# A change to a kernel

A Trainium2 kernel in raw Bass. Each change is traced through the code before it is run; then its result is given, and at the end why.

## The inputs

From the reference program:

~~~python
D_MODEL = 2048
BATCH = 1
SEQ = 256
DEPTH = 2
DEC_BATCH = 1
DEC_SEQ = 64
PAST_LEN = 128
CHUNK = 64
N_META = 16
ROPE_THETA = 10000.0
EPS = 1e-6
Q_BLOCK = 128
N_AB = (DEPTH + 1) // 2
N_CD = DEPTH // 2
A_HEADS = 8
A_KV_HEADS = 2
A_HEAD_DIM = D_MODEL // 2 // A_HEADS
IDX_HEADS = 16
IDX_DIM = 64
TOPK_MAX = 256
B_HEADS = 8
B_Q_RANK = D_MODEL // 4
B_KV_RANK = D_MODEL // 8
B_NOPE = 128
B_ROPE = 64
B_V = D_MODEL // 2 // B_HEADS
C_WIDTH = D_MODEL // 2
C_BLOCKS = 8
C_BLOCK = C_WIDTH // C_BLOCKS
CONV_W = 4
RG_C = 8.0
D_HEADS = 4
D_KDIM = D_MODEL // 2 // D_HEADS
D_VDIM = 256
D_FF = 4 * D_MODEL
AB_SPLITS = [A_HEADS * A_HEAD_DIM, A_KV_HEADS * A_HEAD_DIM, A_KV_HEADS * A_HEAD_DIM,
             IDX_HEADS * IDX_DIM, IDX_DIM, IDX_HEADS, B_Q_RANK, B_KV_RANK, B_ROPE]
AB_IN = sum(AB_SPLITS)
AB_OUT = A_HEADS * A_HEAD_DIM + B_HEADS * B_V
CD_SPLITS = [C_WIDTH, C_WIDTH, D_HEADS * D_KDIM, D_HEADS * D_KDIM, D_HEADS * D_VDIM, D_HEADS * D_VDIM]
~~~

The reference program's inputs, by name, type and shape:

~~~text
x_prompt: float32 [1, 256, 2048]
x_sample: float32 [1, 64, 2048]
cache_a_k: float32 [1, 1, 128, 2, 128]
cache_a_v: float32 [1, 1, 128, 2, 128]
cache_a_kidx: float32 [1, 1, 128, 64]
cache_b_latent: float32 [1, 1, 128, 256]
cache_b_krope: float32 [1, 1, 128, 64]
state_c_conv: float32 [1, 1, 3, 1024]
state_c_h: float32 [1, 1, 1024]
state_d_s: float32 [1, 1, 4, 256, 256]
meta_tokens: float32 [16, 2048]
norm_mix: float32 [2, 2048]
norm_mlp: float32 [2, 2048]
ab_w_in: float32 [1, 2048, 3472]
ab_w_out: float32 [1, 2048, 2048]
a_q_norm: float32 [1, 128]
a_k_norm: float32 [1, 128]
b_q_lat_norm: float32 [1, 512]
b_w_uq: float32 [1, 512, 1536]
b_kv_lat_norm: float32 [1, 256]
b_w_ukv: float32 [1, 256, 2048]
b_qn_norm: float32 [1, 128]
b_qr_norm: float32 [1, 64]
b_kn_norm: float32 [1, 128]
b_kr_norm: float32 [1, 64]
cd_w_in: float32 [1, 2048, 6144]
cd_w_out: float32 [1, 2048, 2048]
c_conv_w: float32 [1, 4, 1024]
c_conv_b: float32 [1, 1024]
c_gate_a_w: float32 [1, 8, 128, 128]
c_gate_a_b: float32 [1, 1024]
c_gate_x_w: float32 [1, 8, 128, 128]
c_gate_x_b: float32 [1, 1024]
c_lambda: float32 [1, 1024]
d_out_norm: float32 [1, 256]
mlp_w_up: float32 [2, 2048, 8192]
mlp_w_down: float32 [2, 8192, 2048]
~~~

## The kernel

This version passes the check below. Parts that the changes do not touch are left out, as marked.

~~~python
from contextlib import ExitStack
import numpy as np
import concourse.bass as bass
from concourse import mybir
F32 = mybir.dt.float32
F32R = mybir.dt.float32r
ACT = mybir.ActivationFunctionType
ALU = mybir.AluOpType
P = 128
D = 2048
KT = D // P
NS_TOK, NMETA, SEQ = 64, 16, 256
TP = NMETA + SEQ
T = NS_TOK + TP
# ... lines 15 to 18 left out
UNIT = 1024
CU = 8
NR = 4
U_ABIN, N_ABIN = 0, 7
# ... lines 23 to 25 left out
U_ABOUT = U_V + 2
U_MLP0 = U_ABOUT + 4 * CU
U_CDIN, N_CDIN = U_MLP0 + 32 * CU, 12
GATE_CHUNKS, GATE_AT = (2, 3, 4, 5), 6
U_CDOUT = U_CDIN + N_CDIN * CU + len(GATE_CHUNKS)
U_MLP1 = U_CDOUT + 4 * CU
N_UNITS = U_MLP1 + 32 * CU
G_ABIN = 0
G_ABOUT = G_ABIN + N_ABIN
G_MLP0 = G_ABOUT + 4
G_CDIN = G_MLP0 + 32
G_CDOUT = G_CDIN + N_CDIN
G_MLP1 = G_CDOUT + 4
# ... lines 39 to 53 left out
GAIN = {}
# ... lines 55 to 59 left out
    GAIN[_name] = _n
    _n += _w
NGAIN = _n
# ... lines 63 to 67 left out
class Chain:
    def __init__(self, eng, sem):
        self.eng, self.sem, self.n = eng, sem, 0
# ... lines 71 to 74 left out
    def need(self, n):
        self.eng.wait_ge(self.sem, n)
    def link(self, ins):
        self.need(self.mark(ins))
def build(nc, x_in, wstream, gains_in, cst_in, tabs_in, adm_in, ret_in, decq_in,
# ... lines 80 to 82 left out
    with ctx:
        def sem(name):
            return ctx.enter_context(nc.semaphore(name))
# ... lines 86 to 92 left out
        def place(name, shape, offset, dt=F32):
            size = int(np.prod(shape[1:])) * 4
            assert offset % 32 == 0 and offset + size <= end, (name, offset, size, end)
            return nc.alloc_sbuf_tensor_at(name, shape, dt, offset=offset)
        TB = T * 4
        x = keep("x", [P, KT, T])
        stage = keep("stage", [P, NR, UNIT])
        w_hi = keep("w_hi", [P, NR, UNIT], F32R)
        w_lo = keep("w_lo", [P, NR, UNIT], F32R)
# ... lines 102 to 104 left out
        rstd = keep("rstd", [P, T])
        gains = keep("gains", [P, NGAIN])
# ... lines 107 to 110 left out
        sp8 = keep("sp8", [P, 2, 8])
        spt = keep("spt", [P, 4, 8])
        hlast = keep("hlast", [P, 8, 2])
        clast = keep("clast", [P, 8, 2, 3])
        cstate = keep("cstate", [P, 8, 3])
# ... lines 116 to 121 stand in the diff
        mol = place("mol", [P, KT, T], A + KT * TB, F32R)
        qlath = place("qlath", [P, 4, T], A, F32R)
        qlatl = place("qlatl", [P, 4, T], A + KT * TB, F32R)
        lath = place("lath", [P, 2, KEYS], A + 8 * TB, F32R)
        latl = place("latl", [P, 2, KEYS], A + 8 * TB + 2 * KEYS * 4, F32R)
        sdq = place("sdq", [P, T], A + 14 * TB)
        sqq = place("sqq", [P, 12, T], A + 20 * TB)
        rbq = place("rbq", [P, 4, T], A + 24 * TB)
        sdk = place("sdk", [P, KEYS], A + 28 * TB)
        B = A + 2 * KT * TB
# ... lines 132 to 137 stand in the diff
        adm = place("adm", [P, SEG[3]], C2)
        C3 = C2 + SEG[3] * 4
        lat = place("lat", [P, 2, KEYS], C3)
        W = C3 + 2 * KEYS * 4
# ... lines 142 to 147 left out
        sdr = place("sdr", [P, T], W + 3 * SEG[3] * 4 + 4 * TB)
# ... lines 149 to 163 left out
        ssq = place("ssq", [P, 4, T], W)
# ... lines 165 to 185 left out
        s0 = place("s0", [P, 2, 4, 256], B)
        so = place("so", [P, 4, 2, 256], B + 8192)
        qd = place("qd", [P, 2, 2, NS_TOK], B + 16384)
        osq = place("osq", [P, 2, T], B + 17408)
        osd = place("osd", [P, T], B + 17408 + 2 * TB)
        PS = ctx.enter_context(nc.psum_tensor("PS", [P, 8, 512], F32))
        def gcol(name, i=0, rows=slice(0, P)):
            c = GAIN[name] + i
            return gains[rows, c:c + 1]
        stage_full = [sem(f"stage_full{i}") for i in range(NR)]
        hi_ready = sem("hi_ready")
# ... lines 197 to 204 stand in the diff
        xh_ready, xl_ready = sem("xh_ready"), sem("xl_ready")
        ssq_ready, ssum_done, rms_ready = sem("ssq_ready"), sem("ssum_done"), sem("rms_ready")
        dchain, pchain = sem("dchain"), sem("pchain")
# ... lines 208 to 239 left out
        sp_exp, sp_abs, sp_ready = sem("sp_exp"), sem("sp_abs"), sem("sp_ready")
# ... lines 241 to 253 left out
        def halves(k):
            cs = (ALL, LIVE)[k // 2]
            t0 = (DK, DQ)[k // 2] + 4 * (k % 2)
            v = z2[:, t0:t0 + 4, :].rearrange("p (h e) t -> p h e t", e=2)
            cosb, sinb = (tab[:, i, cs].unsqueeze(1).to_broadcast([P, 2, cs.stop - cs.start]) for i in range(2))
# ... lines 259 to 265 stand in the diff
                 (slice(NMETA + NS_TOK, T),) * 2)
        CD_COLS = [ALL, ALL, LIVE, LIVE, ALL, ALL, LIVE, LIVE, ALL, ALL, LIVE, LIVE]
        def SB(n):
            return 4 * (1 - NORM_G[n] % 2) + 3
# ... lines 270 to 286 stand in the diff
            for u in range(N_UNITS // NR * NR, N_UNITS):
                sp.wait_ge(lo_ready, u - NR + 1)
                sp.dma_start(stage[:, u % NR, :], wstream[u]).then_inc(stage_full[u % NR], 16)
        @block.scalar
        def _(act):
            def split(u, i=None, per=0):
                s = u % NR
                act.wait_ge(stage_full[s], at(i, 16 * per // NR, 16 * (u // NR + 1)))
                if u >= NR:
                    act.wait_ge(unit_done, at(i, per, u - NR + 1))
                act.activation(w_hi[:, s, :], stage[:, s, :], ACT.Copy).then_inc(hi_ready, 1)
# ... lines 298 to 304 left out
            def norm_tiles(n, t0, t1):
                for t in range(t0, t1):
                    for src, dst in MOVES if n == 2 else ((COLS[n],) * 2,):
                        e = act.activation(xh[:, t, dst], x[:, t, src], ACT.Copy, scale=gcol("norm", 16 * n + t))
                    e.then_inc(xh_ready, 1)
            def norm_ahead(n):
                def f(k):
                    if k == NR:
                        act.wait_ge(evac, X_FINAL[n] - 1)
# ... lines 314 to 316 left out
            def norm_rest(n):
                act.wait_ge(evac, X_FINAL[n])
                norm_tiles(n, 12, KT)
            def rms(n):
                def f():
                    act.wait_ge(ssum_done, n + 1)
                    act.activation(rstd[:, COLS[n]], PS[:, SB(n), COLS[n]], ACT.Sqrt, scale=1.0 / D,
                                   bias=gcol("eps")).then_inc(rms_ready, 1)
                return f
            def attend(g0, h0, sb):
                pb, ob = 4 - sb, 6 - sb
                for s in range(8 + 3):
# ... lines 329 to 336 left out
                    if 2 <= s < 10:
# ... lines 338 to 341 left out
                        act.activation(pta[:, g % 2], PS[:, pb, :].rearrange("p (a b) -> p a b", a=4),
                                       ACT.Copy).then_inc(pta_ready, 1)
                    if s >= 3:
                        g = g0 + s - 3
                        act.wait_ge(o_psum, g + 1)
                        act.activation(moh[:, h0 + s - 3, :], PS[:, ob + g % 2, 0:T],
                                       ACT.Copy).then_inc(moh_ready, 1)
            def mlp(n, u_mlp, g_mlp, L, whole, ahead=None):
                cs = COLS[n]
                def body(f):
                    for c in range(4):
                        step(u_mlp + CU * c, f, 64, hook=rms(n) if whole and c == 0 else None)
                        g = 16 * L + c
                        act.wait_ge(evac, at(f, 8, g_mlp + c + 1))
                        if not (whole and c == 0 and L == 0):
                            act.wait_ge(hl_ready, at(f, 4, g))
                        act.activation(mt2[:, :, cs], mt1[:, :, cs], ACT.Square).then_inc(hsq_done, 1)
                        act.wait_ge(hsq_done, at(f, 4, g + 1))
                        act.activation(hh[:, 4 * c:4 * c + 4, cs], mt2[:, :, cs], ACT.Copy).then_inc(hh_ready, 1)
                    for c in range(4):
                        step(u_mlp + 32 + CU * c, f, 64, each=ahead if c == 3 else None)
                return body
            def mlp_last(u_mlp, g_mlp, L):
                f = 3
                cs = LIVE
                for c in range(4):
                    step(u_mlp + 64 * f + CU * c)
                    g = 16 * L + 4 * f + c
                    act.wait_ge(evac, g_mlp + 8 * f + c + 1)
                    act.wait_ge(hl_ready, g)
                    act.activation(mt2[:, :, cs], mt1[:, :, cs], ACT.Square).then_inc(hsq_done, 1)
                    act.wait_ge(hsq_done, g + 1)
                    act.activation(hh[:, 4 * c:4 * c + 4, cs], mt2[:, :, cs], ACT.Copy).then_inc(hh_ready, 1)
                for c in range(4):
                    step(u_mlp + 64 * f + 32 + CU * c, last=c == 3)
# ... lines 377 to 406 stand in the diff
                for n, (gc, k) in enumerate(IDX_AT):
                    if (g, j) == (gc, k + 4):
                        for h in (2 * n, 2 * n + 1):
# ... lines 410 to 413 left out
                            act.activation(rt[:, h % 2, 0:416], PS[:, b, 0:416], ACT.Relu, scale=1.0 / 32)
                            act.activation(rt[:, h % 2, 416:752], PS[:, b + 1, 0:336], ACT.Relu,
                                           scale=1.0 / 32).then_inc(relu_ready, 1)
                if g == 4 and j == 9:
                    act.wait_ge(evac, 4)
                    act.wait_ge(qi_turned, 2)
                    act.activation(sqm[:, 0:2, :], zt[:, CKV:CKV + 2, :], ACT.Square).then_inc(latsq, 1)
                if g == 4 and j == 10:
                    act.wait_ge(latms, 1)
                    act.activation(sdm[:, 0, :], PS[:, 7, 0:T], ACT.Sqrt, scale=1.0 / 256,
                                   bias=gcol("eps")).then_inc(latsd, 1)
                    act.wait_ge(va_psum, 1)
                    act.activation(vA[:, 2:4, :], PS[:, 5, :].rearrange("p (a b) -> p a b", a=2), ACT.Copy)
                    act.activation(vA[0:80, 1, :], PS[0:80, 6, 0:256], ACT.Copy).then_inc(tok_copied, 1)
                if g == 5 and j == 4:
                    act.wait_ge(evac, 5)
                    act.activation(sqm[:], zt[:, CQ:CQ + 4, :], ACT.Square).then_inc(latsq, 1)
                if g == 5 and j == 7:
                    act.wait_ge(latms, 2)
                    act.activation(sdm[:, 1, :], PS[:, 0, 0:T], ACT.Sqrt, scale=1.0 / 512,
                                   bias=gcol("eps")).then_inc(latsd, 1)
                if (g, j) in ((6, 4), (7, 3)):
                    if g == 6:
                        act.wait_ge(idx_added, 16)
                    act.wait_ge(evac, g)
                    act.activation(sq4[:], zt4[:, g - 1], ACT.Square).then_inc(qa_sq, 1)
                if g == 6 and j == 5:
                    act.wait_ge(lat_ready, 2)
                    act.wait_ge(past_in, 80)
                    act.activation(qlath[:], zt[:, CQ:CQ + 4, :], ACT.Copy).then_inc(lath_ready, 1)
                if g == 6 and j == 11:
                    act.activation(lath[:], lat[:], ACT.Copy).then_inc(lath_ready, 1)
                if (g, j) in ((6, 6), (7, 5)):
                    act.wait_ge(qa_ms, g - 5)
                    act.activation(sdr[0:8], PS[0:8, 4 * (1 - g % 2), 0:T], ACT.Sqrt,
                                   bias=gcol("eps", rows=slice(0, 8))).then_inc(qa_sd, 1)
# ... lines 450 to 457 stand in the diff
                split(U_UQ + 4 + k)
                ab_piece(7, 4 + k)
                if k % 2:
                    c = k // 2
                    act.wait_ge(qkv_evac, c + 1)
                    act.activation(sqq[:, 4 * c:4 * c + 4], qb[:, 4 * c:4 * c + 4, :], ACT.Square).then_inc(qb_sq, 1)
            act.wait_ge(qb_ms, 1)
# ... lines 465 to 470 stand in the diff
                    act.wait_ge(out_s, 64)
                k4 = kn[:, 4 * c:4 * c + 4, :]
                act.activation(k4, PS[:, 0:4, 0:KEYS], ACT.Copy).then_inc(kn_raw, 1)
                act.wait_ge(kn_raw, c + 1)
                act.activation(sqk[:, c], k4, ACT.Square).then_inc(kn_sq, 1)
                split(U_KN + 4 + c)
            for c in range(2):
                act.wait_ge(unit_done, U_V + c + 1)
                dst = vB[:, :, 512 * c:512 * c + 512]
                act.activation(dst[0:80, 1, :], PS[0:80, 1, :], ACT.Copy)
                act.activation(dst[:, 0, :], PS[:, 0, :], ACT.Copy)
                act.activation(dst[:, 2:4, :], PS[:, 2:4, :], ACT.Copy).then_inc(qkv_evac, 1)
# ... lines 483 to 496 left out
            def gate_piece(c, j):
                g = c - 2
                if 0 <= g < 4:
                    if j == 4:
                        act.wait_ge(evac, G_CDIN + 1 + g // 2)
# ... lines 502 to 510 left out
                        act.activation(cxp[:, :, 6 + NS_TOK + NMETA:], src[:, :, NMETA + NS_TOK:],
                                       ACT.Copy).then_inc(cx_copied, 1)
# ... lines 513 to 515 left out
                    if j == 10:
# ... lines 517 to 520 left out
                        for n in range(4):
                            dst, bias = (rg, "ga_b") if n < 2 else (ig, "gx_b")
# ... lines 523 to 525 left out
                if 0 <= g < 4:
                    if j == 5:
                        act.wait_ge(gate_ready, 4 * g + 4)
                        act.wait_ge(sp_ready, 2)
                        for n in range(2):
                            act.activation(av[:, n, :], rg[:, n, :], ACT.Exp,
                                           scale=sp8[:, 1, 2 * g + n:2 * g + n + 1]).then_inc(exp_ready, 1)
                        for n in range(2):
                            act.activation(tv[:, n, :], rg[:, n, :], ACT.Tanh,
                                           scale=sp8[:, 0, 2 * g + n:2 * g + n + 1]).then_inc(tanh_ready, 1)
# ... lines 536 to 545 left out
                if c == 6 and j == 11:
                    act.activation(t1[:, 4:8, LIVE], t1[:, 4:8, LIVE], ACT.Sigmoid,
                                   scale=2 * 0.7978845608028654).then_inc(gelu_sig, 1)
# ... lines 549 to 577 left out
            for h in range(4):
# ... lines 579 to 588 left out
                act.activation(osd[:, LIVE], PS[:, 0, LIVE], ACT.Sqrt, scale=1.0 / 256,
                               bias=gcol("eps")).then_inc(osd_ready, 1)
# ... lines 591 to 606 left out
        def _(dve):
# ... lines 608 to 622 left out
            def norm_tiles(n, t0, t1):
                for t in range(t0, t1):
                    dve.wait_ge(xh_ready, 16 * n + t + 1)
                    for src, dst in MOVES if n == 2 else ((COLS[n],) * 2,):
                        e = dve.scalar_tensor_tensor(xl[:, t, dst], x[:, t, src], gcol("norm", 16 * n + t),
                                                     xh[:, t, dst].bitcast(F32), ALU.mult, ALU.subtract)
                    e.then_inc(xl_ready, 1)
# ... lines 630 to 637 left out
            def rms(n):
                dve.wait_ge(rms_ready, n + 1)
                ch.link(dve.reciprocal(rstd[:, COLS[n]], rstd[:, COLS[n]]))
# ... lines 641 to 652 left out
            def attend(g0, h0, bias, scale, sb):
                pb, ob = 4 - sb, 6 - sb
                for s in range(8 + 3):
# ... lines 656 to 686 left out
                    if s >= 3:
                        g = g0 + s - 3
                        dve.wait_ge(moh_ready, g + 1)
                        dve.tensor_tensor(mol[:, h0 + s - 3, :], PS[:, ob + g % 2, 0:T],
                                          moh[:, h0 + s - 3, :].bitcast(F32),
                                          ALU.subtract).then_inc(mol_ready, 1)
            def take_up(u0, g, c, f, whole, L, cs):
                dve.wait_ge(unit_done, at(f, 64, u0 + CU))
                if not (whole and c == 0 and L == 0):
                    dve.wait_ge(hh_ready, at(f, 4, 16 * L + c))
                dve.scalar_tensor_tensor(mt1[:, :, cs], banks(g, cs), 0.0,
                                         rstd[:, cs].unsqueeze(1).to_broadcast([P, 4, cs.stop - cs.start]),
                                         ALU.max, ALU.mult).then_inc(evac, 1)
            def low_h(c, f, L, cs):
                dve.wait_ge(hh_ready, at(f, 4, 16 * L + c + 1))
                dve.tensor_tensor(hl[:, 4 * c:4 * c + 4, cs], mt2[:, :, cs], hh[:, 4 * c:4 * c + 4, cs].bitcast(F32),
                                  ALU.subtract).then_inc(hl_ready, 1)
            def mlp(n, u_mlp, g_mlp, L, whole, last=False, ahead=None):
                cs = COLS[n]
                def body(f):
                    for c in range(4):
                        def take():
                            if whole and c == 0:
                                rms(n)
                            take_up(u_mlp + CU * c, g_mlp + c, c, f, whole, L, cs)
                        step(u_mlp + CU * c, take, f, 64)
                        low_h(c, f, L, cs)
                    for c in range(4):
                        step(u_mlp + 32 + CU * c,
# ... lines 716 to 742 stand in the diff
                a, b = (slice(0, 64), slice(64, P)) if side == 0 else (slice(64, P), slice(0, 64))
                n = q.shape[1]
                tb = tab[a, k + 1, :].unsqueeze(1).to_broadcast([64, n, T])
                if gain is None:
                    return ch.mark(dve.tensor_tensor(out[b], q[a], tb, ALU.mult))
# ... lines 748 to 762 stand in the diff
                        ch.link(dve.scalar_tensor_tensor(kk_, zt[:, KK, :], gcol("kk"), tab[:, 2, :], ALU.mult,
# ... lines 764 to 773 stand in the diff
                        ch.link(dve.tensor_scalar(sdm[:, 0, :], PS[:, 3, 0:T], gcol("mkr"), gcol("mki"),
                                                  ALU.mult, ALU.add))
                        dve.tensor_tensor(kk_, kk_, sdm[:, 0, :], ALU.mult).then_inc(k_turned, 1)
                if g in (2, 3):
                    q4 = zt4[:, g - 1]
                    if j == 4:
                        dve.wait_ge(evac, g)
# ... lines 781 to 786 left out
                    if j == 7:
                        ch.need(ch.n)
                        dve.tensor_tensor(q4, q4, rb4[:], ALU.add).then_inc(qi_turned, 1)
# ... lines 790 to 803 left out
                if g == 4 and j == 11:
                    dve.wait_ge(latsd, 1)
                    ch.link(dve.reciprocal(sdm[:, 0, :], sdm[:, 0, :]))
                    dve.wait_ge(evac, 4)
# ... lines 808 to 811 left out
                if g == 5 and j == 9:
                    dve.wait_ge(latsd, 2)
                    ch.link(dve.reciprocal(sdm[:, 1, :], sdm[:, 1, :]))
                    dve.wait_ge(evac, 5)
# ... lines 816 to 866 left out
            for k in range(6):
                if k % 2:
                    c = k // 2
                    dve.wait_ge(unit_done, U_UQ + 2 * c + 2)
# ... lines 871 to 873 left out
                if k == 3:
                    dve.wait_ge(lath_ready, 2)
                    dve.tensor_tensor(latl[:], lat[:], lath[:].bitcast(F32), ALU.subtract).then_inc(latl_ready, 1)
# ... lines 877 to 891 left out
            dve.reciprocal(sdk[0:8], sdk[0:8]).then_inc(kn_rinv, 1)
            ch.need(ch.n)
            ch.mark(dve.tensor_tensor(q4, q4, tabb(2, 4), ALU.mult))
            ch.need(ch.n)
            dve.tensor_tensor(q4, q4, rbq[:], ALU.add).then_inc(qb_turned, 1)
            split(U_KN + 7)
            for c, t0, bank in ((0, 0, 4), (1, 4, 0)):
                dve.wait_ge(kn_bc, c + 1)
                k_ = kn[:, t0:t0 + 4, :]
                dve.scalar_tensor_tensor(k_, k_, gcol("kn"), PS[:, bank:bank + 4, 0:KEYS], ALU.mult,
                                         ALU.mult).then_inc(kn_turned, 1)
            attend(8, 8, adm, 192 ** -0.5, 4)
            for c in range(4):
                step(U_ABOUT + CU * c, lambda: take_added(U_ABOUT + CU * c, G_ABOUT + c, c, ALL),
# ... lines 906 to 911 stand in the diff
            def state_queries(h):
                if h >= 2:
# ... lines 914 to 919 left out
            def gate_piece(c, j):
                g = c - 2
                if 0 <= g < 4:
# ... lines 923 to 943 left out
                    if j == 8:
                        dve.wait_ge(xch_ready, g + 1)
                        dve.tensor_tensor(xcl[:], xc[:], xch[:].bitcast(F32), ALU.subtract).then_inc(xcl_ready, 1)
                g = c - 3
                if 0 <= g < 4:
                    if j == 7:
                        dve.wait_ge(asq_ready, g + 1)
                        dve.scalar_tensor_tensor(tv[:], rg[:], 1.0, tv[:], ALU.add, ALU.mult).then_inc(w_ready, 1)
# ... lines 952 to 960 left out
                if 7 <= c <= 10:
                    k = c - 7
                    x1, x2, cosb, sinb, rr_ = halves(k)
# ... lines 964 to 1007 left out
            for h in range(4):
# ... lines 1009 to 1029 left out
                dve.tensor_tensor(mol[:, 8 + 2 * h:10 + 2 * h, LIVE], dg,
                                  moh[:, 8 + 2 * h:10 + 2 * h, LIVE].bitcast(F32),
                                  ALU.subtract).then_inc(dol_ready, 1)
# ... lines 1033 to 1042 left out
        def _(pe):
            def product(u, j, kt, rh, rl, first, last, bank0, m=4, cols=ALL):
                s = u % NR
                for o in range(m):
                    c = 512 * j + P * o
                    wh, wl = w_hi[:, s, c:c + P], w_lo[:, s, c:c + P]
                    out = PS[:, bank0 + o, cols]
                    pe.matmul(out, wh, rh, start=first, stop=False)
                    pe.matmul(out, wh, rl, start=False, stop=False)
                    mm = pe.matmul(out, wl, rh, start=False, stop=last)
                return mm
            def chunk(u0, g, xh, xl, i=None, su=0, sg=0, need=None, hook=None, cs=ALL, ks=range(CU)):
                if g >= 2 or i is not None:
                    pe.wait_ge(evac, at(i, sg, g - 1))
                for k in ks:
                    if need:
                        need(k)
                    pe.wait_ge(lo_ready, at(i, su, u0 + k + 1))
                    for j in range(2):
                        kt = 2 * k + j
                        mm = product(u0 + k, j, kt, xh[:, kt, cs], xl[:, kt, cs], kt == 0, kt == KT - 1,
                                     4 * (g % 2), cols=cs)
                    mm.then_inc(unit_done, 1)
                    if hook:
                        hook(k)
            def need_x(n):
                return lambda k: pe.wait_ge(xl_ready, 16 * n + 2 * k + 2)
            def sum_squares(n):
# ... lines 1071 to 1081 stand in the diff
            def attend(g0, scores, values, sb, tail):
                pb, ob = 4 - sb, 6 - sb
                for s in range(8 + 3):
                    if s < 8:
# ... lines 1086 to 1088 left out
                        for q, (t0, k0, k1) in enumerate(QT):
# ... lines 1090 to 1109 left out
                    if s >= 3:
# ... lines 1111 to 1116 left out
                        for q, (t0, t1_) in enumerate(QN):
# ... lines 1118 to 1122 left out
                            for a, (slot, k) in enumerate(full):
# ... lines 1124 to 1128 left out
            def sel(kind, j, n=8):
                c = GAIN[kind] + 15 - j
                return gains[:, c:c + n]
            def spread(out, j, rows, n=8):
                return pe.matmul(out, ident[0:n, j:j + 1].to_broadcast([n, P]), rows, start=True, stop=True)
# ... lines 1134 to 1147 stand in the diff
                        for q, (t0, _, _) in enumerate(QT):
                            mm = pe.transpose(PS[:, 0, 16 * q:16 * q + 16], zt[0:16, WI, t0:t0 + P],
                                              ident[0:16, 0:16])
                        mm.then_inc(k_psum, 1)
                    if (g, k) in IDX_AT:
# ... lines 1153 to 1156 left out
                        if n == 3:
                            pe.wait_ge(evac, 4)
# ... lines 1159 to 1180 left out
                    if (g, k) == (5, 2):
                        pe.wait_ge(evac, 5)
# ... lines 1183 to 1186 left out
                    if (g, k) in ((6, 2), (7, 1)):
                        pe.wait_ge(evac, g)
# ... lines 1189 to 1198 left out
                return hook
            for g in range(N_ABIN):
# ... lines 1201 to 1205 left out
                if g == 5:
                    pe.wait_ge(latsd, 1)
                    pe.wait_ge(tok_copied, 2)
# ... lines 1209 to 1216 stand in the diff
            pe.wait_ge(qa_turned, 1)
            for c in range(3):
                if c:
                    pe.wait_ge(qkv_evac, c)
                for k in range(2):
                    u = U_UQ + 2 * c + k
                    pe.wait_ge(lo_ready, u + 1)
                    for j in range(2):
                        kt = 2 * k + j
                        mm = product(u, j, kt, qlath[:, kt, :], qlatl[:, kt, :], kt == 0, kt == 3, 4)
                    mm.then_inc(unit_done, 1)
# ... lines 1228 to 1240 left out
            def keys_b(c):
                u = U_KN + c
                pe.wait_ge(lo_ready, u + 1)
# ... lines 1244 to 1250 left out
                mm.then_inc(unit_done, 1)
# ... lines 1252 to 1314 left out
            for c in range(1, 4):
                chunk(U_ABOUT + CU * c, G_ABOUT + c, moh, mol)
            def mlp(n, u_mlp, g_mlp, L, whole):
                def body(f):
                    for c in range(4):
                        if whole and c == 1:
                            pe.wait_ge(rms_ready, n + 1)
                        chunk(u_mlp + CU * c, g_mlp + c, xh, xl, f, 64, 8,
                              need=need_x(n) if whole and c == 0 else None,
                              hook=sum_squares(n) if whole and c == 0 else None, cs=COLS[n])
                    for c in range(4):
                        chunk(u_mlp + 32 + CU * c, g_mlp + 4 + c, hh, hl, f, 64, 8, cs=COLS[n],
# ... lines 1327 to 1335 stand in the diff
                for d in range(2):
                    k_, v_ = z2[:, DK + 2 * h + d], z2[:, DV + 2 * h + d]
# ... lines 1338 to 1345 left out
            for c in range(N_CDIN):
                g = G_CDIN + c
                u0, nu = cd_chunk(c)
                pe.wait_ge(evac, g - 1)
                if c == 1:
                    pe.wait_ge(rms_ready, 3)
                if c - 1 in GATE_CHUNKS:
                    pe.wait_ge(gate_ready, 4 * (c - 2))
                for j in range(nu):
                    u = u0 + j
                    s = u % NR
                    if nu > CU and j == GATE_AT:
                        b = c - 2
                        pe.wait_ge(evac, g)
                        pe.wait_ge(xcl_ready, b + 1)
                        pe.wait_ge(lo_ready, u + 1)
# ... lines 1362 to 1367 left out
                    else:
# ... lines 1369 to 1371 left out
                        pe.wait_ge(lo_ready, u + 1)
                        for i in range(2):
                            kt = 2 * k + i
# ... lines 1375 to 1440 left out
            pe.wait_ge(evac, G_CDIN + 12)
# ... lines 1442 to 1453 left out
            chunk(U_CDOUT, G_CDOUT, moh, mol, need=lambda k: pe.wait_ge(dol_ready, max(1, k - 2)),
                  hook=lambda k: output_squares(3) if k == 0 else None, cs=LIVE)
            pe.wait_ge(od_ready, 4)
            pe.wait_ge(st_sample, 4)
            chunk(U_CDOUT + CU, G_CDOUT + 1, moh, mol, cs=LIVE)
# ... lines 1459 to 1479 stand in the diff
                    else:
                        ch.link(pool.tensor_tensor(sst[:, :, cs], xg, xg, ALU.mult))
                        e = pool.tensor_tensor(ssq[:, :, cs], ssq[:, :, cs], sst[:, :, cs], ALU.add)
                        if g < 3:
                            ch.link(e)
                ch.link(e)
                ch.link(pool.tensor_tensor(ssq[:, 0:2, cs], ssq[:, 0:2, cs], ssq[:, 2:4, cs], ALU.add))
                for src, dst in MOVES if n == 2 else ((cs, cs),):
                    e = pool.tensor_tensor(ssq[:, 2 if n == 2 else 0, dst], ssq[:, 0, src], ssq[:, 1, src], ALU.add)
                e.then_inc(ssq_ready, 1)
            outs = [0]
            def send(dst, src):
# ... lines 1492 to 1498 stand in the diff
                e = pool.tensor_copy(pairrow[0:16, j].rearrange("p (r e f) -> p r e f", r=2, e=2), pair)
            e.then_inc(pair_ready, 1)
# ... lines 1501 to 1503 left out
            for slot, (src, dst) in enumerate(((0, 0), (0, 32), (32, 0), (32, 32))):
# ... lines 1505 to 1510 left out
            pool.wait_ge(evac, 4)
# ... lines 1512 to 1522 left out
            pool.wait_ge(ssum_done, 3)
            pool.wait_ge(xl_ready, 48)
# ... lines 1525 to 1529 left out
            pool.wait_ge(evac, G_CDIN + 2)
# ... lines 1531 to 1562 left out
            for k in range(4):
                x1, x2, cosb, sinb, rr_ = halves(k)
# ... lines 1565 to 1648 left out
def kernel(**inputs):
# ... lines 1650 to 1660 left out
    x_in = tok.T.reshape(KT, P, T).transpose(1, 0, 2)
# ... lines 1662 to 1697 left out
    wstream = np_.concatenate(
# ... lines 1699 to 1711 left out
    gains = np_.concatenate(
# ... lines 1713 to 1757 left out
~~~

## The check

Each version is built for the chip and then run in the instruction-level simulator with its race detector on. The run must end, and the outputs must be finite and agree with the reference within bounds. A version can fail by a data race, a semaphore race, a deadlock, NaN or inf, wrong values, a read of memory that it has not written, or a refusal by the build. The simulator fills memory that was never written with NaN and refuses most reads of bytes that still belong to an earlier tile. The race detector takes semaphore waits and drains, with what follows from them, as order. Queue order serves between TensorE's matmuls and transposes, except in the row-tile case below; on another engine it does not order a compute instruction's write after an earlier compute instruction's read, whatever the distance. It also counts as data races, when nothing orders them, two engines on one PSUM bank and 32-partition quadrant, reads included; two matmuls from different row tiles of one tiling mode into one bank and quadrant; and two Pool instructions in which different Q7 cores both read or both write the same 16 partitions, the cores being counted from each operand's start partition. A wait on an engine's compute instruction covers its earlier compute instructions. Most reads of SBUF or PSUM bytes last written under another tensor's name are refused, padding included.

## Change 1, to the kernel above

~~~diff
--- before.py
+++ after.py
@@ -116,6 +116,7 @@
         ident, ones = cst[:, 0, :], cst[:, 1, :]
         decq = place("decq", [P, 4, NS_TOK], tab_at + 2 * TB)
         A = cur[0]
+        warm = place("warm", [P, 512], A + 30 * TB, F32R)
         xh = place("xh", [P, KT, T], A, F32R)
         xl = place("xl", [P, KT, T], A + KT * TB, F32R)
         moh = place("moh", [P, KT, T], A, F32R)
@@ -132,6 +133,7 @@
         zt = place("zt", [P, 28, T], B)
         qb = place("qb", [P, 12, T], B)
         kn = place("kn", [P, 8, KEYS], B + 12 * TB)
+        xsq = place("xsq", [P, KT, T], B + 12 * TB)
         C = B + 28 * TB
         kpad = place("kpad", [P, 4, KEYS], C)
         C2 = C + 4 * KEYS * 4
@@ -197,8 +199,10 @@
         lo_ready = sem("lo_ready")
         unit_done = sem("unit_done")
         evac = sem("evac")
+        w_first, hi_first, lo_first, warm_zero, xsq_ready = (
+            sem("w_first"), sem("hi_first"), sem("lo_first"), sem("warm_zero"), sem("xsq_ready"))
         const_in = sem("const_in")
-        x_in_s, gains_in_s = [sem(f"x_in_s{i}") for i in range(5)], sem("gains_in_s")
+        x_in_s, gains_in_s = [sem(f"x_in_s{i}") for i in range(10)], sem("gains_in_s")
         x_moved, y_outs = sem("x_moved"), sem("y_outs")
         past_in = sem("past_in")
         pad_zero = sem("pad_zero")
@@ -259,7 +263,7 @@
             return v[:, :, 0, cs], v[:, :, 1, cs], cosb, sinb, rr[:, :, :, cs]
         X_FINAL = [0, G_MLP0, G_CDIN, G_MLP1]
         NORM_G = [G_ABIN, G_MLP0, G_CDIN, G_MLP1]
-        X_PIECES = [(0, 2), (2, 4), (4, 8), (8, 12), (12, 16)]
+        X_PIECES = [(t, t + 1) for t in range(4)] + [(t, t + 2) for t in range(4, KT, 2)]
         ALL, LIVE = slice(0, T), slice(NMETA, T)
         COLS = [ALL, ALL, ALL, LIVE]
         MOVES = ((slice(0, NS_TOK), SAMPLE), (slice(NS_TOK, NS_TOK + NMETA), slice(0, NMETA)),
@@ -270,17 +274,27 @@
         IDX_AT = [(3, 4), (3, 5), (3, 6)] + [(4, k) for k in range(1, 6)]
         @block.sync
         def _(sp):
-            sp.dma_start(gains[:], gains_in).then_inc(gains_in_s, 16)
-            for what in ("w0", "x0", "x1", "w1", "x2", "w2", "w3", "x3", "x4"):
-                s = int(what[1])
-                if what[0] == "w":
-                    sp.dma_start(stage[:, s, :], wstream[s]).then_inc(stage_full[s], 16)
-                else:
-                    a, b = X_PIECES[s]
-                    sp.dma_start(x[:, a:b], x_in[:, a:b]).then_inc(x_in_s[s], 16)
+            def x_piece(i):
+                a, b = X_PIECES[i]
+                sp.dma_start(x[:, a:b], x_in[:, a:b]).then_inc(x_in_s[i], 16)
+            for u in range(2):
+                sp.dma_start(stage[:, u, 0:512], wstream[u, :, 0:512]).then_inc(w_first, 16)
+                x_piece(2 * u)
+                sp.dma_start(stage[:, u, 512:UNIT], wstream[u, :, 512:UNIT]).then_inc(stage_full[u], 16)
+                x_piece(2 * u + 1)
+            for u in range(2, CU):
+                if u >= NR:
+                    sp.wait_ge(lo_ready, u - NR + 1)
+                sp.dma_start(stage[:, u % NR, :], wstream[u]).then_inc(stage_full[u % NR], 16)
+                x_piece(u + 2)
             sp.dma_start(cst[:], cst_in).then_inc(const_in, 16)
+            sp.wait_ge(lo_ready, CU - NR + 1)
+            sp.dma_start(stage[:, 0, :], wstream[CU]).then_inc(stage_full[0], 16)
             sp.dma_start(tab[:], tabs_in[:, 0:4, :]).then_inc(const_in, 16)
-            with sp.Fori(1, N_UNITS // NR) as i:
+            for s in range(1, NR):
+                sp.wait_ge(lo_ready, CU + s + 1 - NR)
+                sp.dma_start(stage[:, s, :], wstream[CU + s]).then_inc(stage_full[s], 16)
+            with sp.Fori(CU // NR + 1, N_UNITS // NR) as i:
                 for s in range(NR):
                     sp.wait_ge(lo_ready, i * NR + (s + 1 - NR))
                     sp.dma_start(stage[:, s, :], wstream[i * NR + s]).then_inc(stage_full[s], 16)
@@ -377,30 +391,47 @@
                     if c:
                         act.wait_ge(evac, G_END - 4 + c)
                         act.dma_start(y_out[:, 4 * c - 4:4 * c], x[:, 4 * c - 4:4 * c]).then_inc(y_outs, 16)
-            act.wait_ge(gains_in_s, 16)
-            lam = gains[:, GAIN["lam"]:GAIN["lam"] + 8]
-            act.activation(spt[:, 0, :], lam, ACT.Abs).then_inc(sp_abs, 1)
-            act.wait_ge(sp_abs, 1)
-            act.activation(spt[:, 1, :], spt[:, 0, :], ACT.Exp, scale=-1.0).then_inc(sp_exp, 1)
-            for u, i_ in ((0, (0, 1)), (1, (2,)), (2, ()), (3, (3, 4))):
+            act.dma_start(gains[:], gains_in).then_inc(gains_in_s, 16)
+            def x_piece(i):
+                act.wait_ge(x_in_s[i], 16)
+                norm_tiles(0, *X_PIECES[i])
+            def squares(g):
+                act.activation(xsq[:, 4 * g:4 * g + 4, :], x[:, 4 * g:4 * g + 4, :], ACT.Square).then_inc(xsq_ready, 1)
+            for u in range(2):
+                act.wait_ge(w_first, 16 * (u + 1))
+                act.activation(w_hi[:, u, 0:512], stage[:, u, 0:512], ACT.Copy).then_inc(hi_first, 1)
+                if u == 0:
+                    act.wait_ge(gains_in_s, 16)
+                x_piece(2 * u)
+                act.wait_ge(stage_full[u], 16)
+                act.activation(w_hi[:, u, 512:UNIT], stage[:, u, 512:UNIT], ACT.Copy).then_inc(hi_ready, 1)
+                x_piece(2 * u + 1)
+            for u in range(2, NR):
                 split(u)
-                for i in i_:
-                    act.wait_ge(x_in_s[i], 16)
-                    norm_tiles(0, *X_PIECES[i])
+                x_piece(u + 2)
+            def start_piece(j):
+                if 4 <= j < 8:
+                    x_piece(j + 2)
+                    squares(j - 4)
+            def softplus_input():
+                lam = gains[:, GAIN["lam"]:GAIN["lam"] + 8]
+                act.activation(spt[:, 0, :], lam, ACT.Abs).then_inc(sp_abs, 1)
+                act.wait_ge(sp_abs, 1)
+                act.activation(spt[:, 1, :], spt[:, 0, :], ACT.Exp, scale=-1.0).then_inc(sp_exp, 1)
             def ab_piece(g, j):
                 if g == 0 and 5 <= j < 10:
                     dst, src = ((kk[:, 0:PAST], past_kk), (kA[:, :, 0:PAST], past_k), (lat[:, :, 0:PAST], past_lat),
                                 (adm[:], adm_in), (vA[:, 0, :], past_v))[j - 5]
                     act.dma_start(dst, src).then_inc(past_in, 16)
                 if g == 1:
-                    if j == 4:
+                    if j == 5:
                         act.wait_ge(evac, 1)
                         act.activation(sq4[:, 0:3], zt[:, 0:3, :], ACT.Square).then_inc(k_sq, 1)
-                    if j == 6:
+                    if j == 7:
                         act.wait_ge(k_ms, 1)
                         act.activation(sdr[0:8], PS[0:8, 0, 0:T], ACT.Sqrt, bias=gcol("eps", rows=slice(0, 8))
                                        ).then_inc(k_sd, 1)
-                    if j == 9:
+                    if j == 10:
                         act.wait_ge(k_psum, 1)
                         act.activation(wiT[:].rearrange("p a b -> p (a b)"), PS[:, 0, 0:48],
                                        ACT.Copy).then_inc(tok_copied, 1)
@@ -450,8 +481,12 @@
             for g in range(N_ABIN):
                 for j in range(NR, CU + NR):
                     split(U_ABIN + CU * g + j)
-                    if g == 0 and j == NR + 5:
-                        rms(0)()
+                    if g == 0:
+                        start_piece(j)
+                    if g == 0 and j == NR + 7:
+                        act.wait_ge(ssum_done, 1)
+                        act.activation(rstd[:].rearrange("p (a b) -> p a b", a=2), PS[:, 0:2, T:T + T // 2], ACT.Sqrt,
+                                       scale=1.0 / D, bias=gcol("eps")).then_inc(rms_ready, 1)
                     ab_piece(g, j)
             ab_piece(7, 3)
             for k in range(6):
@@ -465,6 +500,7 @@
             act.activation(sdq[0:16], PS[0:16, 4, 0:T], ACT.Sqrt, bias=gcol("eps", rows=slice(0, 16))
                            ).then_inc(qb_sd, 1)
             attend(0, 0, 0)
+            softplus_input()
             for c in range(2):
                 act.wait_ge(unit_done, U_KN + c + 1)
                 if c == 0:
@@ -716,27 +752,46 @@
                              lambda: take_added(u_mlp + 32 + CU * c, g_mlp + c, c, cs, f, 64), f, 64,
                              last=last and c == 3, each=ahead if c == 3 else None)
                 return body
-            dve.wait_ge(gains_in_s, 16)
-            for u, i_ in ((0, (0, 1)), (1, (2,)), (2, ()), (3, (3, 4))):
+            dve.memset(warm[:].bitcast(F32), 0.0).then_inc(warm_zero, 1)
+            for u in range(2):
+                dve.wait_ge(hi_first, u + 1)
+                dve.tensor_tensor(w_lo[:, u, 0:512], stage[:, u, 0:512], w_hi[:, u, 0:512].bitcast(F32),
+                                  ALU.subtract).then_inc(lo_first, 1)
+                if u == 0:
+                    dve.wait_ge(gains_in_s, 16)
+                norm_tiles(0, 2 * u, 2 * u + 1)
+                dve.wait_ge(hi_ready, u + 1)
+                dve.tensor_tensor(w_lo[:, u, 512:UNIT], stage[:, u, 512:UNIT], w_hi[:, u, 512:UNIT].bitcast(F32),
+                                  ALU.subtract).then_inc(lo_ready, 1)
+                norm_tiles(0, 2 * u + 1, 2 * u + 2)
+            for u in range(2, NR):
                 split(u)
-                for i in i_:
-                    norm_tiles(0, *X_PIECES[i])
-            u_, z_, z2_ = spt[:, 1, :], spt[:, 2, :], spt[:, 3, :]
-            dve.wait_ge(sp_exp, 1)
-            ch.link(dve.tensor_scalar(z_, u_, 2.0, None, ALU.add))
-            ch.link(dve.reciprocal(z_, z_))
-            ch.link(dve.tensor_tensor(z_, z_, u_, ALU.mult))
-            ch.link(dve.tensor_tensor(z2_, z_, z_, ALU.mult))
-            ch.link(dve.tensor_scalar(u_, z2_, 1.0 / 17, 1.0 / 15, ALU.mult, ALU.add))
-            for k in (13, 11, 9, 7, 5, 3, 1):
-                ch.link(dve.tensor_tensor(u_, u_, z2_, ALU.mult))
-                ch.link(dve.tensor_scalar(u_, u_, 1.0 / k, None, ALU.add))
-            ch.link(dve.tensor_tensor(u_, u_, z_, ALU.mult))
-            lam = gains[:, GAIN["lam"]:GAIN["lam"] + 8]
-            ch.link(dve.tensor_scalar(z_, lam, -1.0, 0.0, ALU.mult, ALU.max))
-            ch.link(dve.scalar_tensor_tensor(u_, u_, 2.0, z_, ALU.mult, ALU.add))
-            dve.tensor_scalar(sp8[:, 0, :], u_, 8.0, None, ALU.mult).then_inc(sp_ready, 1)
-            dve.tensor_scalar(sp8[:, 1, :], u_, -8.0, None, ALU.mult).then_inc(sp_ready, 1)
+                norm_tiles(0, 2 * u, 2 * u + 2)
+            def start_sum(j):
+                if 6 <= j < 9:
+                    dve.wait_ge(xsq_ready, j - 4)
+                    n = 4 * (j - 5)
+                    ch.link(dve.tensor_tensor(xsq[:, 0:4], xsq[:, 0:4], xsq[:, n:n + 4], ALU.add))
+                if j == 8:
+                    ch.link(dve.tensor_tensor(xsq[:, 0:2], xsq[:, 0:2], xsq[:, 2:4], ALU.add))
+                    dve.tensor_tensor(ssq[:, 0], xsq[:, 0], xsq[:, 1], ALU.add).then_inc(ssq_ready, 1)
+            def softplus():
+                u_, z_, z2_ = spt[:, 1, :], spt[:, 2, :], spt[:, 3, :]
+                dve.wait_ge(sp_exp, 1)
+                ch.link(dve.tensor_scalar(z_, u_, 2.0, None, ALU.add))
+                ch.link(dve.reciprocal(z_, z_))
+                ch.link(dve.tensor_tensor(z_, z_, u_, ALU.mult))
+                ch.link(dve.tensor_tensor(z2_, z_, z_, ALU.mult))
+                ch.link(dve.tensor_scalar(u_, z2_, 1.0 / 17, 1.0 / 15, ALU.mult, ALU.add))
+                for k in (13, 11, 9, 7, 5, 3, 1):
+                    ch.link(dve.tensor_tensor(u_, u_, z2_, ALU.mult))
+                    ch.link(dve.tensor_scalar(u_, u_, 1.0 / k, None, ALU.add))
+                ch.link(dve.tensor_tensor(u_, u_, z_, ALU.mult))
+                lam = gains[:, GAIN["lam"]:GAIN["lam"] + 8]
+                ch.link(dve.tensor_scalar(z_, lam, -1.0, 0.0, ALU.mult, ALU.max))
+                ch.link(dve.scalar_tensor_tensor(u_, u_, 2.0, z_, ALU.mult, ALU.add))
+                dve.tensor_scalar(sp8[:, 0, :], u_, 8.0, None, ALU.mult).then_inc(sp_ready, 1)
+                dve.tensor_scalar(sp8[:, 1, :], u_, -8.0, None, ALU.mult).then_inc(sp_ready, 1)
             def tabb(k, n):
                 return tab[:, k, :].unsqueeze(1).to_broadcast([P, n, T])
             def half_sines(out, q, k, side, gain=None):
@@ -748,15 +803,19 @@
                 return ch.mark(dve.scalar_tensor_tensor(out[b], q[a], gcol(gain, rows=a), tb, ALU.mult, ALU.mult))
             def ab_piece(g, j):
                 side = PS[:, 4 * (1 - g % 2):4 * (1 - g % 2) + 4, 0:T]
+                if g == 0:
+                    if 4 <= j < 8:
+                        norm_tiles(0, 2 * j, 2 * j + 2)
+                    start_sum(j)
                 if g == 1:
                     kA_, kk_ = kA[:, :, PAST:], kk[:, PAST:]
-                    if j == 4:
+                    if j == 5:
                         dve.wait_ge(evac, 1)
                         ka = zt[:, KA:KA + 2, :]
                         half_sines(rb4[:, 0:2], ka, 0, 0, "ak")
                         half_sines(rb4[:, 0:2], ka, 0, 1, "ak")
                         ch.mark(dve.scalar_tensor_tensor(kA_, ka, gcol("ak"), tabb(0, 2), ALU.mult, ALU.mult))
-                    if j == 5:
+                    if j == 6:
                         k_ = zt[:, KK:KK + 1, :]
                         half_sines(rb4[:, 2:3], k_, 2, 0, "kk")
                         half_sines(rb4[:, 2:3], k_, 2, 1, "kk")
@@ -764,10 +823,10 @@
                                                          ALU.mult))
                         ch.mark(dve.tensor_tensor(kA_, kA_, rb4[:, 0:2], ALU.add))
                         ch.mark(dve.tensor_tensor(kk_, kk_, rb4[:, 2], ALU.add))
-                    if j == 6:
+                    if j == 7:
                         dve.wait_ge(k_sd, 1)
                         dve.reciprocal(sdr[0:8], sdr[0:8]).then_inc(k_rinv, 1)
-                    if j == 9:
+                    if j == 10:
                         dve.wait_ge(k_psum, 1)
                         ch.need(ch.n)
                         dve.tensor_tensor(kA_, kA_, PS[:, 1:3, 0:T], ALU.mult).then_inc(k_turned, 1)
@@ -906,6 +965,7 @@
                      each=norm_ahead(1) if c == 3 else None)
             norm_rest(1)
             mlp(1, U_MLP0, G_MLP0, 0, True)(0)
+            softplus()
             with dve.Fori(1, 3) as f:
                 mlp(1, U_MLP0, G_MLP0, 0, False)(f)
             mlp(1, U_MLP0, G_MLP0, 0, False, ahead=norm_ahead(2))(3)
@@ -1071,11 +1131,8 @@
                 def f(k=5):
                     if k != 5:
                         return
-                    if n == 0:
-                        pe.wait_ge(const_in, 32)
                     pe.wait_ge(ssq_ready, n + 1)
-                    if n:
-                        pe.wait_ge(evac, NORM_G[n])
+                    pe.wait_ge(evac, NORM_G[n])
                     pe.matmul(PS[:, SB(n), COLS[n]], ones, ssq[:, 2 if n == 2 else 0, COLS[n]], start=True,
                               stop=True).then_inc(ssum_done, 1)
                 return f
@@ -1134,14 +1191,14 @@
             def ab_side(g):
                 def hook(k):
                     bank = 4 * (1 - g % 2)
-                    if (g, k) == (1, 1):
+                    if (g, k) == (1, 2):
                         pe.wait_ge(evac, 1)
                         pe.wait_ge(k_sq, 1)
                         for j, kind in enumerate(("sel128", "sel128", "sel64")):
                             mm = pe.matmul(PS[0:8, 0, 0:T], sel(kind, j), sq4[:, j, :], start=j == 0,
                                            stop=j == 2)
                         mm.then_inc(k_ms, 1)
-                    if (g, k) == (1, 4):
+                    if (g, k) == (1, 5):
                         pe.wait_ge(k_rinv, 1)
                         for j in range(3):
                             spread(PS[:, 1 + j, 0:T], j, sdr[0:8])
@@ -1209,8 +1266,26 @@
                 if g == 6:
                     pe.wait_ge(latsd, 2)
                 if g == 0:
-                    chunk(U_ABIN, 0, xh, xl, need=need_x(0), hook=sum_squares(0))
-                    pe.wait_ge(rms_ready, 1)
+                    pe.wait_ge(warm_zero, 1)
+                    for n in range(9):
+                        pe.matmul(PS[:, 7, :], warm[:, 0:P], warm[:], start=True, stop=True)
+                    for u in range(2):
+                        for j in range(2):
+                            if j == 0:
+                                pe.wait_ge(lo_first, u + 1)
+                            else:
+                                pe.wait_ge(lo_ready, u + 1)
+                            kt = 2 * u + j
+                            pe.wait_ge(xl_ready, kt + 1)
+                            mm = product(u, j, kt, xh[:, kt, :], xl[:, kt, :], kt == 0, False, 0)
+                        mm.then_inc(unit_done, 1)
+                    chunk(U_ABIN, 0, xh, xl, need=need_x(0), ks=range(2, CU))
+                    pe.wait_ge(const_in, 32)
+                    pe.wait_ge(ssq_ready, 1)
+                    for h in range(2):
+                        mm = pe.matmul(PS[:, h, T:T + T // 2], ones, ssq[:, 0, T // 2 * h:T // 2 * (h + 1)], start=True,
+                                       stop=True)
+                    mm.then_inc(ssum_done, 1)
                 else:
                     chunk(U_ABIN + CU * g, g, xh, xl, hook=ab_side(g))
             pe.wait_ge(latl_ready, 1)
@@ -1327,9 +1402,8 @@
                               need=(lambda k: pe.wait_ge(hl_ready, at(f, 4, 16 * L + k // 2 + 1)))
                               if c == 0 else None)
                 return body
-            mlp(1, U_MLP0, G_MLP0, 0, True)(0)
-            with pe.Fori(1, 4) as f:
-                mlp(1, U_MLP0, G_MLP0, 0, False)(f)
+            for f in range(4):
+                mlp(1, U_MLP0, G_MLP0, 0, f == 0)(f)
             def tokens_first(h):
                 if h:
                     pe.wait_ge(ktok_ready, h)
@@ -1459,21 +1533,15 @@
             with pe.Fori(1, 2) as i:
                 for c in range(2):
                     chunk(U_CDOUT + CU * c, G_CDOUT + c, moh, mol, i, 2 * CU, 2, cs=LIVE)
-            mlp(3, U_MLP1, G_MLP1, 1, True)(0)
-            with pe.Fori(1, 4) as f:
-                mlp(3, U_MLP1, G_MLP1, 1, False)(f)
+            for f in range(4):
+                mlp(3, U_MLP1, G_MLP1, 1, f == 0)(f)
         @block.gpsimd
         def _(pool):
             ch = Chain(pool, pchain)
             def sum_squares(n):
                 cs = COLS[n]
                 for g in range(4):
-                    if n == 0:
-                        for i, (a, b) in enumerate(X_PIECES):
-                            if 4 * g <= a < 4 * g + 4:
-                                pool.wait_ge(x_in_s[i], 16)
-                    else:
-                        pool.wait_ge(evac, X_FINAL[n] - 3 + g)
+                    pool.wait_ge(evac, X_FINAL[n] - 3 + g)
                     xg = x[:, 4 * g:4 * g + 4, cs]
                     if g == 0:
                         ch.link(pool.tensor_tensor(ssq[:, :, cs], xg, xg, ALU.mult))
@@ -1492,7 +1560,6 @@
                 pool.dma_start(dst, src).then_inc(out_s, 16)
                 outs[0] += 16
             pool.memset(kpad[:], 0.0).then_inc(pad_zero, 1)
-            sum_squares(0)
             pool.wait_ge(const_in, 32)
             for j in range(4):
                 pair = ident[0:16, 8 + 2 * j:10 + 2 * j].unsqueeze(1).unsqueeze(3).to_broadcast([16, 2, 2, 32])
~~~

### Trace

1. Hunks in order.
- `warm` [P,512] F32R at A+30·TB (2048 bytes).
- `xsq` [P,16,T] at B+12·TB.
- New semaphores `w_first`, `hi_first`, `lo_first`, `warm_zero`, `xsq_ready`; `x_in_s` grows to 10.
- `X_PIECES` becomes four single tiles and six pairs.
- SP: units 0 and 1 load in halves, units 2 to 11 are unrolled, and the Fori starts at 3.
- ACT: takes the gains DMA, splits the halves, squares x into `xsq`, delays the softplus input, moves g=1 pieces one unit later, and reads PS banks 0 and 1 at columns T to T+168 for the first rms.
- DVE: memset of `warm`, half subtractions, the sum of squares, delayed softplus.
- PE: sum_squares(0) generic form dropped; nine warm matmuls into bank 7, first two units by halves, two ones-matmuls into banks 0 and 1; Fori over f unrolled twice.
- Pool: sum_squares(0) removed.

2. `warm` bytes. TB = 336·4 = 1344. `xl` runs from A+16·TB to A+32·TB, so `warm` (A+40320 to A+42368) lies on `xl` tiles 14 and 15. It is written by `dve.memset(warm[:].bitcast(F32), 0.0).then_inc(warm_zero, 1)` and read after `pe.wait_ge(warm_zero, 1)`. Tiles 14 and 15 of `xl` are written by DVE `norm_tiles(0, 2 * j, 2 * j + 2)` at j=7, each after `dve.wait_ge(xh_ready, ...)`. Is that write ordered after the nine PE reads? ACT's split(4) has `act.wait_ge(unit_done, ...)` at 1, unit_done 1 comes from PE after the warm matmuls, and ACT's xh_ready 15 follows that wait. The order holds. The later reads of tiles 14 and 15 see full rows written under the name `xl`.

3. `xsq` bytes. B+12·TB to B+28·TB is `zt` tiles 12 to 27; `kpad` begins at B+28·TB, so Pool's memset does not touch it. The `zt` tiles from 12 up belong to chunk 3 and later. The last `xsq` reader is the DVE add with `then_inc(ssq_ready, 1)`; PE waits `ssq_ready` 1 before chunk 1, and the later evacuations rest on later unit_done values. This closes even for DVE's own write after read.

4. x pieces and squares. Pieces 0 to 3 are tiles 0 to 3; pieces 4 to 9 are (4,6) to (14,16). ACT: u=0 takes pieces 0 and 1, u=1 takes 2 and 3, u=2 piece 4, u=3 piece 5, j=4 to 7 pieces 6 to 9. Squares: j=4 reads tiles 0-3, j=5 tiles 4-7, j=6 tiles 8-11 (pieces 6, 7 taken at j=4, 5), j=7 tiles 12-15 (piece 9 taken just before). All have been waited on. DVE norm: tiles 0 to 3 singly, 4 to 7 for u=2, 3, then 8 to 15; xh_ready runs 1 to 16 in the same order.

5. DVE sum. j=6 waits xsq_ready 2 and adds n=4; j=7 waits 3 and adds 8; j=8 waits 4 and adds 12. `ch.link` orders each add. Nothing is missing.

6. SP counts. u=4 waits lo_ready 1, u=7 waits 4, unit 8 waits 5, s=1 to 3 wait 6 to 8, and the Fori at i=3 waits 9. stage_full[0] gets 16 from the second half of unit 0, then one 16 per unit 4, 8, 12. ACT's split expects 16·(u//NR+1), which agrees, and successive DMAs on one slot are separated by lo_ready.

7. `w_first`. SP issues, for u in 0 and 1, `sp.dma_start(stage[:, u, 0:512], wstream[u, :, 0:512]).then_inc(w_first, 16)`. Both go to one semaphore. Between them stand an x piece, the second half of unit 0 and another x piece, with no wait at all: the first wait on SP is at u=4. ACT executes `act.wait_ge(w_first, 16 * (u + 1))`, which is 16 for u=0, then reads `stage[:, 0, 0:512]`. Can the 16 be met by something other than unit 0's DMA? Both DMAs are in flight together. The Trainium skill's DMA page states that completion is not FIFO per issuing engine, and that two DMAs in flight sharing one semaphore can let a wait pass before the first has landed, because the later one's engine completions fill the count. So the value 16 may be made of increments of either DMA. Is there another wait covering unit 0's first half before the read? ACT's earlier work is only the gains DMA issue; `stage_full[0]` and `x_in_s[0]` come after the read and belong to other DMAs. Nothing orders it. The wait at 32 for u=1 is sound by itself. This is a wait that different increments can meet.

8. Other shared DMA semaphores. `const_in` takes two DMAs, but the printed waits are for 32, the whole total. x pieces have one semaphore each; gains have one DMA. The pattern is confined to `w_first`.

9. First products and PSUM. PE waits lo_first u+1, then lo_ready u+1, and xl_ready kt+1; tile 0 starts with kt==0 and stop stays False until kt 15 in the remaining chunk. Units 2 to 7 wait xl_ready 6 to 16. The ones-matmuls write columns 336 to 503 of banks 0 and 1 with start=True after the chunk's accumulation ended, so cleared bits cost nothing and the data stay. ACT reads both banks after ssum_done 1 and increments rms_ready. Whether DVE's first evacuation waits rms_ready before reading banks 0 to 3 is in lines left out; `rms` itself opens with `dve.wait_ge(rms_ready, n + 1)`. Bank 7 holds only warm results, overwritten by chunk 1 on PE.

10. Progress. ACT's split(11) needs unit_done 8, which PE gives before it waits const_in 32 and ssq_ready 1; DVE reaches its j=8 sum needing only split(8) (unit_done 5) and xsq_ready 4. SP's tab DMA needs lo_ready 5 only. No cycle appears.

11. Softplus and unrolled loops. sp_exp now comes after ACT's attend(0,0,0), and DVE waits for it after its first MLP body, before `sp_ready` is used in the gates. The PE f loops use the same `at` counts with integers; f==0 gives the whole form once.

12. Weighing. The one fault found is step 7: the wait on `w_first` at 16 with two unordered DMA increments. It does not depend on the schedule, as no wait separates the DMAs. The matching stale read of the stage half is the same fault seen from the data side; the ambiguous wait is met first. The forecast is a semaphore race.

Verdict before the run: it fails with a semaphore race (chance of passing: 10 in 100).

### Result

The version failed with a semaphore race.

~~~text
SemaphoreRace: Activation (I-223) waits for semaphore $108 w_first >= 16, which can be met by SP (I-136) (incremented it to 16) and also by SP (I-140) (incremented it to 32): on hardware the wait may pass after either.
~~~

## Trying a fix

Step 7 found it: I-136 and I-140 are the two first-half DMAs that SP issues on `w_first`, and I-223 is ACT's wait for 16. Each half needs its own semaphore, as `stage_full` has; this keeps both loads in flight, where an SP wait would serialise them.

~~~diff
--- before.py
+++ after.py
@@ -200,6 +200,7 @@
         unit_done = sem("unit_done")
         evac = sem("evac")
-        w_first, hi_first, lo_first, warm_zero, xsq_ready = (
-            sem("w_first"), sem("hi_first"), sem("lo_first"), sem("warm_zero"), sem("xsq_ready"))
+        w_first = [sem(f"w_first{i}") for i in range(2)]
+        hi_first, lo_first, warm_zero, xsq_ready = (
+            sem("hi_first"), sem("lo_first"), sem("warm_zero"), sem("xsq_ready"))
         const_in = sem("const_in")
         x_in_s, gains_in_s = [sem(f"x_in_s{i}") for i in range(10)], sem("gains_in_s")
@@ -279,5 +280,5 @@
                 sp.dma_start(x[:, a:b], x_in[:, a:b]).then_inc(x_in_s[i], 16)
             for u in range(2):
-                sp.dma_start(stage[:, u, 0:512], wstream[u, :, 0:512]).then_inc(w_first, 16)
+                sp.dma_start(stage[:, u, 0:512], wstream[u, :, 0:512]).then_inc(w_first[u], 16)
                 x_piece(2 * u)
                 sp.dma_start(stage[:, u, 512:UNIT], wstream[u, :, 512:UNIT]).then_inc(stage_full[u], 16)
@@ -399,5 +400,5 @@
                 act.activation(xsq[:, 4 * g:4 * g + 4, :], x[:, 4 * g:4 * g + 4, :], ACT.Square).then_inc(xsq_ready, 1)
             for u in range(2):
-                act.wait_ge(w_first, 16 * (u + 1))
+                act.wait_ge(w_first[u], 16)
                 act.activation(w_hi[:, u, 0:512], stage[:, u, 0:512], ACT.Copy).then_inc(hi_first, 1)
                 if u == 0:
~~~

Each `w_first[u]` receives one increment of 16, and ACT waits for exactly that before it reads the half; DVE follows through `hi_first`. One more semaphore is allocated, likely within the 256 on the core, of which some are reserved. No instruction or wait is added, so progress is unchanged. The remaining risk is a second fault behind the first, such as the reuse of `ssq` or `xsq` bytes or the order of the first evacuation, which rests on left-out lines. A pass is likelier than not. Chance of passing: 80 in 100.

The patched version passed the check.

The run confirms that with one semaphore per first-half load the race on `w_first` is gone and no second fault shows; the patched version was not run on a chip. The patch cures the fault: both loads stay in flight, the change is kept whole, and one semaphore is spent. The forecast's risk in the first evacuation rests on left-out lines, as it says itself.

## Why change 1 failed

The rule is from the Trainium skill's page on DMA: completion is not FIFO per issuing engine, and two DMAs in flight on one semaphore can fill each other's count. Before the change each of these units came in one DMA on its own `stage_full[s]`.

A chip would be exposed too: per that page, early engine completions of the later load can let ACT copy bytes that have not landed.

The trace in hindsight. Step 7 decided it and holds. Recounted: `warm` at A+40320 lies past tile 13 of `xl`, which ends at A+30·TB = A+40320; the lo_ready waits 1 to 4, 5, 6 to 8, then 9 agree with the code. Step 9 left open the evacuation's wait on `rms_ready`, in lines left out, and step 10 rested partly on DVE's `split`, whose body is not printed; step 2 used only the `unit_done` wait of ACT's `split`, which is printed. The patched version keeps the `warm`, `xsq` and bank 0 and 1 accesses, so the check found no fault there.

To carry over. When several DMAs increment one semaphore and a wait counts only some of them, check that each increment left out is ordered after that wait, or after the increments that the wait counts; otherwise give the DMAs separate semaphores.
